# A change to a kernel

A Trainium2 kernel in raw Bass. Each change is traced through the code before it is run; then its result is given, and at the end why.

## The inputs

From the reference program:

~~~python
D_MODEL = 1024
BATCH = 1
SEQ = 128
DEPTH = 1
DEC_BATCH = 1
DEC_SEQ = 1024
PAST_LEN = 256
GRID_W = 64
MIX_WIDTH = D_MODEL
HG_WIDTH = MIX_WIDTH // 2
HG_HEAD_DIM = 128
HG_HEADS = HG_WIDTH // HG_HEAD_DIM
ATT_WIDTH = MIX_WIDTH - HG_WIDTH
HEAD_DIM = 64
N_HEADS = ATT_WIDTH // HEAD_DIM
N_KV_HEADS = 2
KV_WIDTH = N_KV_HEADS * HEAD_DIM
IN_WIDTH = 5 * HG_WIDTH + ATT_WIDTH + 2 * KV_WIDTH
D_FF = 128 * ((8 * D_MODEL // 3 + 127) // 128)
CHUNK = 16
Q_BLOCK = 128
ROPE_THETA = 10000.0
N_MOD = 9
ALPHA = (2.0 * DEPTH) ** 0.25
BETA = (8.0 * DEPTH) ** -0.25
LN_EPS = 1e-6
RMS_EPS = 1e-6
f32 = jnp.float32
kernel_name = "hymba_hgrn2_gqa_macaron_deepnorm_prefix_dit_step"
_drawn_inputs = setup_inputs
def setup_inputs(seed: int = 0) -> dict:
    key = jax.random.key(seed)
    ks = jax.random.split(key, 24)
    nrm = lambda k, shape, scale: scale * jax.random.normal(k, shape, f32)
    d = D_MODEL
    col_scale = jnp.ones((IN_WIDTH,), f32)
    col_scale = col_scale.at[HG_WIDTH:2 * HG_WIDTH].set(BETA).at[IN_WIDTH - KV_WIDTH:].set(BETA)
    return {
        "x_prompt": nrm(ks[0], (BATCH, SEQ, d), 1.0),
        "x_sample": nrm(ks[1], (DEC_BATCH, DEC_SEQ, d), 1.0),
        "cache_k": nrm(ks[2], (DEC_BATCH, DEPTH, PAST_LEN, N_KV_HEADS, HEAD_DIM), 1.0),
        "cache_v": nrm(ks[3], (DEC_BATCH, DEPTH, PAST_LEN, N_KV_HEADS, HEAD_DIM), 0.5),
        "state_hgrn_fwd": nrm(ks[4], (DEC_BATCH, DEPTH, HG_HEADS, HG_HEAD_DIM, HG_HEAD_DIM), 0.5),
        "state_hgrn_bwd": nrm(ks[5], (DEC_BATCH, DEPTH, HG_HEADS, HG_HEAD_DIM, HG_HEAD_DIM), 0.5),
        "c": nrm(ks[6], (DEC_BATCH, d), 1.0),
        "c_ctx": nrm(ks[7], (d,), 1.0),
        "w_mod": nrm(ks[8], (DEPTH, d, N_MOD * d), 0.5 * d ** -0.5),
        "b_mod": nrm(ks[9], (DEPTH, N_MOD * d), 0.02),
        "w_ffn1_in": nrm(ks[10], (DEPTH, d, 2 * D_FF), BETA * d ** -0.5),
        "w_ffn1_out": nrm(ks[11], (DEPTH, D_FF, d), BETA * D_FF ** -0.5),
        "w_ffn2_in": nrm(ks[12], (DEPTH, d, 2 * D_FF), BETA * d ** -0.5),
        "w_ffn2_out": nrm(ks[13], (DEPTH, D_FF, d), BETA * D_FF ** -0.5),
        "w_in": nrm(ks[14], (DEPTH, d, IN_WIDTH), d ** -0.5) * col_scale,
        "w_out": nrm(ks[15], (DEPTH, MIX_WIDTH, d), BETA * MIX_WIDTH ** -0.5),
        "q_norm_g": 1.0 + nrm(ks[16], (DEPTH, HEAD_DIM), 0.05),
        "k_norm_g": 1.0 + nrm(ks[17], (DEPTH, HEAD_DIM), 0.05),
        "hg_norm_g": 1.0 + nrm(ks[18], (DEPTH, HG_WIDTH), 0.05),
        "lb_logits_fwd": nrm(ks[19], (DEPTH + 1, HG_WIDTH), 0.5),
        "lb_logits_bwd": nrm(ks[20], (DEPTH + 1, HG_WIDTH), 0.5),
        "ln_g": 1.0 + nrm(ks[21], (DEPTH, 3, d), 0.05),
        "ln_b": nrm(ks[22], (DEPTH, 3, d), 0.02),
    }
def setup_inputs(seed=0):
    import zlib
    import numpy as np
    out = dict(_drawn_inputs(seed))
    spreads = {}
    factors = {'cache_k': 8.0,
     'cache_v': 8.0,
     'state_hgrn_fwd': 8.0,
     'state_hgrn_bwd': 8.0,
     'w_ffn1_in': 3.286,
     'w_ffn1_out': 3.288,
     'w_ffn2_in': 3.384,
     'w_ffn2_out': 3.376,
     'q_norm_g': 8.0,
     'hg_norm_g': 8.0}
    for name, (base, spread) in spreads.items():
        noise = np.random.default_rng([zlib.crc32(name.encode()), seed]).standard_normal(out[name].shape)
        drawn = base * np.exp(spread * noise) if base else spread * noise
        out[name] = __import__('jax').numpy.asarray(drawn.astype(out[name].dtype))
    for name, factor in factors.items():
        out[name] = (out[name] * factor).astype(out[name].dtype)
    return out
~~~

## The kernel

This version passes the check below. Parts that the changes do not touch are left out, as marked.

~~~python
from contextlib import ExitStack
import numpy as np
import concourse.bass as bass
from concourse import mybir
ALU = mybir.AluOpType
ACT = mybir.ActivationFunctionType
F32 = mybir.dt.float32
F16 = mybir.dt.float16
F32R = mybir.dt.float32r
I32 = mybir.dt.int32
AX_X = mybir.AxisListType.X
P = 128
D = 1024
KT = D // P
N_LAT, N_CTX = 1024, 128
TOK = N_LAT + N_CTX
NT = TOK // P
CTX_T = N_LAT // P
CH = 384
NCH = TOK // CH
TPC = CH // P
FF = 2816
NB = FF // P
GB = 2
NG = NB // GB
# ... lines 26 to 31 left out
GRID_W = 64
# ... lines 33 to 36 left out
FULL = 2.0 ** -14
# ... lines 38 to 51 left out
    def __init__(self, nc, base):
        self.nc, self.at = nc, base
    def __call__(self, name, shape, dt=F32):
# ... lines 55 to 60 left out
    def __init__(self, eng, sem):
        self.eng, self.sem, self.n = eng, sem, 0
# ... lines 63 to 67 left out
    def begin(self, i, per, before=0):
# ... lines 69 to 75 left out
def power_of_two(nc, link, bound, q, s, full=FULL):
    link(nc.vector.tensor_scalar(q.bitcast(I32), bound.bitcast(I32), EXPONENT, None, ALU.bitwise_and))
    link(nc.vector.tensor_scalar(q, q, TINY, full, ALU.max, ALU.mult))
    link(nc.vector.reciprocal(s, q))
def spread_max(nc, K, out, column):
    return nc.tensor.matmul(out, column.broadcast_to([P, P]), K.ident[:], start=True, stop=True)
def largest(nc, out, x):
    return nc.vector.tensor_reduce(out, x, AX_X, ALU.max, apply_absolute_value=True)
class Feed:
    def __init__(self, K, ctx, nc, tag, src, tmp, banks, scale_i, shift_i, chunks=((0, 3), (3, 6), (6, 9))):
        self.K, self.nc, self.src, self.tmp, self.banks = K, nc, src, tmp, banks
        self.scale_i, self.shift_i, self.chunks = scale_i, shift_i, chunks
        sem = lambda n: K.semaphore(f"{tag}_{n}")
        self.turned, self.affine, self.hi, self.lo = sem("turned"), sem("affine"), sem("feed_hi"), sem("feed_lo")
# ... lines 90 to 103 left out
        K, nc, nb = self.K, self.nc, len(self.banks)
# ... lines 105 to 118 left out
    def scale(self, act, chunks=None):
# ... lines 120 to 122 left out
        K, nc = self.K, self.nc
# ... lines 124 to 131 left out
class Modulation:
    ROWS = (2, 5, 8)
    ORDER = (2, 3, 4, 6, 7, 5, 8)
    STEPS = 2 * KT
# ... lines 136 to 138 left out
        self.K, self.nc = K, nc
# ... lines 140 to 143 left out
        self.row = place("gate_row", [4, 512])
# ... lines 145 to 168 left out
        K, rows1, rows2 = self.K, self.rows1, self.rows2
# ... lines 170 to 207 left out
        nc, K = self.nc, self.K
        link = Chain(gp, self.picked)
# ... lines 210 to 219 left out
        nc, K = self.nc, self.K
# ... lines 221 to 264 left out
        K = self.K
# ... lines 266 to 282 left out
        nc, K = self.nc, self.K
        self.link = link = Chain(dve, self.chain)
# ... lines 285 to 297 left out
        nc, K, link, bounds = self.nc, self.K, self.link, self.bounds
# ... lines 299 to 316 left out
        acc, factor = self.acc[:, v, :], self.silu[:, k, v:v + 1]
# ... lines 318 to 333 left out
        nc, K, M, link, bounds, ncol = self.nc, self.K, self.K.mod, self.link, self.bounds, self.ncol
# ... lines 335 to 360 left out
        nc, K, link, bounds = self.nc, self.K, self.link, self.bounds
# ... lines 362 to 368 left out
class Projections:
# ... lines 370 to 375 left out
        self.K, self.nc = K, nc
# ... lines 377 to 383 left out
        self.part = [fixed(f"ffn1_gated_{i}", [P, D], out_at + 4096 * i) for i in range(2)]
# ... lines 385 to 394 left out
        self.gate = free("ffn1_gate_rows", [P, 2, D])
        self.g = free("qk_norm_rows", [P, 2, DH])
        self.rmax, self.wmax, self.wq, self.ws, self.winv = (
            free(f"qkv_w_{n}", [P, NP]) for n in ("row_max", "max", "unit", "scale", "inverse"))
# ... lines 399 to 405 left out
        self.raw_in, self.w_max, self.w_spread, self.w_scale, self.w_hi, self.w_lo = (
            sem(n) for n in ("w_loaded", "w_max", "w_max_spread", "w_scaled", "w_hi", "w_lo"))
# ... lines 408 to 414 left out
        self.at = {part: i for i, part in enumerate(self.PARTS)}
# ... lines 416 to 443 left out
        K = self.K
# ... lines 445 to 465 left out
        nc, K, feed, W = self.nc, self.K, self.feed, self.W
# ... lines 467 to 549 left out
        nc, K, W, feed = self.nc, self.K, self.W, self.feed
# ... lines 551 to 635 left out
        nc, link = self.nc, self.link
# ... lines 637 to 646 left out
        self.link = Chain(dve, self.chain)
# ... lines 648 to 655 left out
        nc, link = self.nc, self.link
# ... lines 657 to 671 left out
        nc, link, tiles = self.nc, self.link, slice(TPC * g, TPC * (g + 1))
# ... lines 673 to 694 left out
    def rope_query(self, eng, ops, t, *steps):
# ... lines 696 to 700 left out
        for step in steps:
# ... lines 702 to 713 left out
                                              sin[:, :, s, :].unsqueeze(1).broadcast_to([P, NH, 2, DH // 4]), ALU.mult)
            else:
# ... lines 716 to 729 stand in the diff
        def stats(t):
            if t:
# ... lines 732 to 735 left out
        def unit(t):
            dve.wait_ge(self.bn, t + 1)
            dve.wait_ge(self.rstd, t + 1)
            nc.vector.tensor_scalar(Y[:, t, :], Y[:, t, :], self.mv[:, t, 0:1], self.rs[:, t:t + 1],
                                    ALU.subtract, ALU.mult).then_inc(self.z, 1)
        def squares(t):
            dve.wait_ge(self.squared, t + 1)
            nc.vector.tensor_reduce(self.ss[:, t, :], self.sq[t % 2][:].rearrange("p (h d) -> p h d", d=DH), AX_X, ALU.add).then_inc(self.summed, 1)
        rest = lambda c, *pieces: feed.rest_pieces(dve, c, *pieces)
# ... lines 745 to 752 stand in the diff
        unit(1)
        stats(2)
        gated(3)
        unit(2)
# ... lines 757 to 760 left out
        unit(3)
# ... lines 762 to 818 left out
        link = Chain(gp, self.pchain)
# ... lines 820 to 846 left out
class Attention:
# ... lines 848 to 854 left out
    def __init__(self, K, nc, banks, qkv, ring_at):
        self.K, self.nc, self.qkv = K, nc, qkv
# ... lines 857 to 859 left out
        place = Plan(nc, K.att_at)
# ... lines 861 to 876 left out
        self.s_main, self.s_tail, self.s_min, self.ex, self.inverse = (
            sem(n) for n in ("scores", "score_tails", "score_min", "exp", "inverse"))
# ... lines 879 to 904 left out
        K, qkv = self.K, self.qkv
# ... lines 906 to 1051 left out
        nc, K, NU = self.nc, self.K, self.NU
# ... lines 1053 to 1122 left out
        nc, K, NU, qkv = self.nc, self.K, self.NU, self.qkv
# ... lines 1124 to 1178 left out
        nc, qkv = self.nc, self.qkv
# ... lines 1180 to 1197 left out
class OutputSplits:
    LAST = HGH - 1
    ORDER = (4, 5, 6, 7, 0, 1, 2, LAST)
    EARLY = ORDER[:-1]
    W_POOL, O_POOL = 5, 2
    def __init__(self, K, nc, w_at):
        self.K, self.nc = K, nc
        sem = lambda n: K.semaphore(f"mixout_{n}")
        self.w = [nc.alloc_sbuf_tensor_at(f"mixout_w_{x}", [P, KT, D], F16, offset=w_at + 16384 * i) for i, x in enumerate(("hi", "lo"))]
        col = lambda a, n: K.cols[:, C_BMOD + 4 * KT + a:C_BMOD + 4 * KT + a + n]
        self.otops, self.ofac = col(0, KT), col(KT, KT)
        self.otop, self.oall, self.oq, self.os, self.bound = (col(2 * KT + i, 1) for i in range(5))
        self.w_scaled = sem("w_prescaled")
        self.w_ready, self.o_max, self.o_scale, self.w_hi, self.w_lo, self.o_hi, self.o_lo, self.last, self.last_hi, self.last_lo = (
            sem(n) for n in ("w_scaled", "o_max", "o_scaled", "w_hi", "w_lo", "o_hi", "o_lo", "last_o", "last_o_hi", "last_o_lo"))
# ... lines 1213 to 1215 left out
        self.nc.scalar.activation(dst, src, ACT.Copy, scale=factor).then_inc(done, 1)
# ... lines 1217 to 1235 left out
        K = self.K
# ... lines 1237 to 1245 left out
        K = self.K
# ... lines 1247 to 1256 left out
        K, k = self.K, self.ORDER[j]
# ... lines 1258 to 1261 left out
        K, k = self.K, self.LAST
# ... lines 1263 to 1267 left out
        K, k, c = self.K, self.LAST, 2 - n
        cols = slice(c * CH, (c + 1) * CH)
# ... lines 1270 to 1272 left out
class MixOut:
    def __init__(self, K, nc, place, banks, w_at, row_at, feed_at, res_at, affine_at):
        self.K, self.nc = K, nc
        sem = lambda n: K.semaphore(f"mixout_{n}")
        fixed = lambda name, shape, at, dt=F32: nc.alloc_sbuf_tensor_at(f"mixout_{name}", shape, dt, offset=at)
        assert w_at == MIX_W_AT
        self.split = K.split
        assert feed_at == MIX_FEED_AT
        self.gR, self.bR = fixed("residual_ln_g", [P, D], row_at), fixed("residual_ln_b", [P, D], row_at + 4096)
        tmp = [fixed(f"feed_{i}", [P, CH], feed_at + 1536 * i) for i in range(4)]
        self.st, self.mv, self.rs = place("mixout_stats", [P, 2, 6]), place("mixout_meanvar", [P, NT, 2]), place("mixout_rstd", [P, NT])
        self.half = place("mixout_minus_half", [P, 1])
        self.free_at = place.at
        self.gate = place("mixout_gate_rows", [P, 2, D])
        self.gB, self.bB = fixed("ln_g_rows", [P, D], affine_at), fixed("ln_b_rows", [P, D], affine_at + 4096)
        self.xs = [fixed(f"residual_{i}", [P, D], res_at + 4096 * i) for i in range(2)]
        self.feeds = [Feed(K, None, nc, "mixout", K.Y, tmp[0:2], banks[0:4], 7, 6, ((0, 3), (3, 6))),
                      Feed(K, None, nc, "mixout_end", K.Y, tmp[2:4], banks[4:7], 7, 6, ((6, 9),))]
        self.py = banks[4:7]
        self.rows, self.affine_rows, self.res, self.res_used = (
            sem("rows_loaded"), sem("ln_rows_loaded"), [sem("residual_even"), sem("residual_odd")], sem("residual_used"))
        self.chain, self.pchain, self.y_ready, self.y_taken = (sem(n) for n in ("chain", "pool_chain", "y_ready", "y_taken"))
        self.bn, self.rstd, self.z = sem("bn_done"), sem("rstd_done"), sem("z_done")
        self.scaled_rows, self.x2_stored = sem("ln_rows_scaled"), [sem("rows_stored"), sem("last_rows_stored")]
# ... lines 1297 to 1301 left out
        K = self.K
# ... lines 1303 to 1309 left out
        K = self.K
# ... lines 1311 to 1318 left out
        nc, K, split = self.nc, self.K, self.split
# ... lines 1320 to 1371 left out
        nc, link = self.nc, Chain(dve, self.chain)
        self.link = link
# ... lines 1374 to 1391 left out
    def gated(self, dve, t, *halves):
        for half in halves:
            u, cols = 2 * t + half, slice(half * 512, (half + 1) * 512)
# ... lines 1395 to 1407 left out
    def unit(self, dve, t):
# ... lines 1409 to 1413 left out
    def vector(self, dve, win_max, win_scale, win_lo):
        main = self.feeds[0]
        rest = lambda c, *pieces: main.rest_pieces(dve, c, *pieces)
        self.residual(dve, 0)
        for t in range(3):
            self.gated(dve, t, 0, 1)
            self.sums(dve, t)
            self.residual(dve, t + 1)
            if t < 2:
                win_max(t, t, 0)
            self.unit(dve, t)
        win_scale(0, 0)
        for c, t in ((0, 3), (1, 6)):
            self.gated(dve, t, 0, 1)
            self.sums(dve, t)
            if c == 0:
                win_lo(0, 0)
                win_scale(1, 1)
            self.residual(dve, t + 1)
            self.unit(dve, t)
            rest(c, 0, 1)
            self.gated(dve, t + 1, 0)
            rest(c, 2, 3)
            self.gated(dve, t + 1, 1)
            self.sums(dve, t + 1)
            rest(c, 4, 5)
            self.residual(dve, t + 2)
            self.unit(dve, t + 1)
            self.gated(dve, t + 2, 0)
            rest(c, 6, 7)
            if c == 0:
                win_lo(1, 1)
            self.gated(dve, t + 2, 1)
            self.sums(dve, t + 2)
            self.residual(dve, t + 3)
            if c == 0:
                dve.wait_ge(self.affine_rows, 32)
                for rows in (self.gB, self.bB):
                    self.nc.vector.tensor_scalar(rows[:], rows[:], ALPHA, None, ALU.mult).then_inc(self.scaled_rows, 1)
            self.unit(dve, t + 2)
    def pool(self, gp):
        nc, link = self.nc, Chain(gp, self.pchain)
        link(nc.gpsimd.memset(self.half[:], -0.5))
        for t in range(NT):
# ... lines 1458 to 1463 stand in the diff
    POS = {x: i for i, x in enumerate(ORDER)}
    SHARED_ROWS = 6
    def __init__(self, K, nc, tag, place, ln_i, gate_i, out_dst, res_at):
        self.K, self.nc, self.ln_i, self.gate_i, self.out_dst = K, nc, ln_i, gate_i, out_dst
        sem = lambda n: K.semaphore(f"{tag}_{n}")
        self.gate = place(f"{tag}_gate_rows", [P, 2, D])
# ... lines 1470 to 1475 left out
        self.top, self.all, self.q, self.s = (place(f"{tag}_chunk_{n}", [P, NCH]) for n in ("top", "all_max", "unit", "scale"))
        self.fac, self.row = place(f"{tag}_chunk_factor", [P, NCH, GB]), place(f"{tag}_chunk_row_max", [P, GB])
        self.oq = place(f"{tag}_last_wout_unit", [P, GB])
        fixed = lambda name, shape, at: nc.alloc_sbuf_tensor_at(f"{tag}_last_{name}", shape, F16, offset=at)
        at = place.at + 512
# ... lines 1481 to 1494 left out
        K = self.K
# ... lines 1496 to 1512 left out
        link = Chain(gp, self.pchain)
# ... lines 1514 to 1558 left out
        self.link = Chain(dve, self.chain)
        dve.wait_ge(self.rows, 32)
    def tile(self, dve, t, m, py, y_ready, y_added, done):
        nc, Y, link, c = self.nc, self.K.Y, self.link, t // TPC
        dve.wait_ge(self.merged, t + 1)
        for half in range(2):
            cols = slice(half * 512, (half + 1) * 512)
# ... lines 1566 to 1581 left out
class Pieces:
    COUNT = 2 * NT
    def __init__(self, K, nc, mix, sums_made, at):
        self.K, self.nc, self.mix, self.sums_made = K, nc, mix, sums_made
        self.piece = nc.alloc_sbuf_tensor_at("residual_piece", [P, D // 2], F32, offset=at)
        self.loaded, self.multiplied, self.made, self.stored = (K.semaphore(f"residual_piece_{n}") for n in ("loaded", "multiplied", "made", "stored"))
# ... lines 1588 to 1602 left out
    def affine(self, gp, *numbers):
        for n in numbers:
            cols = slice(n % 2 * (D // 2), (n % 2 + 1) * (D // 2))
# ... lines 1606 to 1610 left out
class Quarters:
    HALF, WIDE, KH = TOK // 2, TOK // 4, KT // 2
    ORDER = ((1, 0), (1, 1), (2, 0), (2, 1), (6, 0), (6, 1), (5, 0), (7, 0), (5, 1), (7, 1), (4, 0), (3, 0), (4, 1), (3, 1))
    PER = len(ORDER)
    POOL_PER_K = 17
    def __init__(self, K, nc, tag, first_block, blocks, spots, staging_at, parts_at):
        self.K, self.nc, self.first_block, self.blocks = K, nc, first_block, blocks
        sem = lambda n: K.semaphore(f"{tag}_{n}")
        fixed = lambda name, shape, at, dt=F32: nc.alloc_sbuf_tensor_at(f"{tag}_{name}", shape, dt, offset=at)
        unit = 4 * self.WIDE
        spots = [a + unit * i for a, b in spots for i in range((b - a) // unit)]
        assert len(spots) >= 34, len(spots)
        spots = iter(spots)
        self.S = {j: [[None] * self.KH, [None] * self.KH] for j in (1, 2, 3, 4)}
        for k in range(self.KH):
            for j in (1, 2, 3, 4):
                for a, x in enumerate(("hi", "lo")):
                    self.S[j][a][k] = fixed(f"a_sum_{j}_{x}_{k}", [P, self.HALF], next(spots), F16)
        self.x1 = [fixed(f"first_product_{c}", [P, self.WIDE], next(spots)) for c in range(2)]
        self.staged = fixed("w_sums", [P, 3, self.KH * P], staging_at)
        self.tmp = [fixed(f"a_sum_tmp_{i}", [P, self.HALF], staging_at + 4 * self.HALF * i) for i in range(3)]
        self.parts = [[fixed(f"w_sums_{s}_{x}", [P, 3, self.KH * P], parts_at + 6144 * s + 3072 * i, F16) for i, x in enumerate(("hi", "lo"))]
                      for s in range(2)]
        self.made, self.summed, self.w_summed, self.w_hi = sem("a_sums"), sem("a_sum_steps"), sem("w_sums_made"), sem("w_sums_hi")
        self.w_chain = sem("w_sum_steps")
        self.products, self.copied, self.joined, self.silu_1, self.silu_2, self.gated = (
            sem(n) for n in ("products", "copied", "joined", "silu_first_half", "silu_second_half", "gated"))
        self.at = {pc: i for i, pc in enumerate(self.ORDER)}
# ... lines 1639 to 1642 left out
    def done(self, blk, p, c):
        return self.PER * self.number(blk) + self.at[p, c] + 1
    def sums(self, gp, fed, rows_done):
        nc, K, H, n = self.nc, self.K, self.HALF, 0
        t0, t1, t2 = (t[:] for t in self.tmp)
        hi, lo = K.A
        def link(ins):
            nonlocal n
            n += 1
            ins.then_inc(self.summed, 1)
            gp.wait_ge(self.summed, n)
# ... lines 1654 to 1690 left out
    def operands(self, p, c, k, a, win, parts):
        K, KH = self.K, self.KH
        first, second = slice(c * self.WIDE, (c + 1) * self.WIDE), slice(self.HALF + c * self.WIDE, self.HALF + (c + 1) * self.WIDE)
        part = lambda j: parts[:, j, k * P:(k + 1) * P]
# ... lines 1695 to 1703 left out
def ffn_phase(nc, K, place, banks, tag, w_in, w_out, unit_i, first=False, out_dst=None):
    with ExitStack() as ctx:
# ... lines 1706 to 1711 left out
        spare_at = place.at
# ... lines 1713 to 1715 left out
        oraw = [place(f"{tag}_wout_raw_{s}", [P, D]) for s in range(GB)]
        hf = [place(f"{tag}_h_{x}", [P, GB, TOK]) for x in ("even", "odd")]
# ... lines 1718 to 1723 stand in the diff
        hrow = place(f"{tag}_h_row_max", [P, GB])
        htop, hall, hq, hs = (place(f"{tag}_h_{n}", [P, 1]) for n in ("top", "all_max", "unit", "scale"))
# ... lines 1726 to 1738 stand in the diff
            pieces = Pieces(K, nc, mix, quarters.made, spare_at + 6144)
        pa, pu, py = banks[0:2], banks[2:4], banks[4:7]
        h_all, w_all = banks[7][:, 0:P], [banks[7][:, P:2 * P], banks[7][:, 2 * P:3 * P]]
        raw_in = [sem("win_loaded_even"), sem("win_loaded_odd")]
        w_max, w_spread, w_scale, in_hi, in_lo = (sem(n) for n in ("win_max", "win_max_spread", "win_scaled", "win_hi", "win_lo"))
        out_in = [sem("wout_loaded_even"), sem("wout_loaded_odd")]
        o_scale, out_hi, out_lo = sem("wout_scaled"), sem("wout_hi"), sem("wout_lo")
        au, silu, hprod, h_hi, h_lo = sem("au_ready"), sem("silu_done"), sem("h_done"), sem("h_hi"), sem("h_lo")
        h_max, h_spread, h_scale = sem("h_max"), sem("h_max_spread"), sem("h_scaled")
        y_ready, y_added, chain = sem("y_ready"), sem("y_added"), sem("chain")
# ... lines 1749 to 1751 left out
        UPG = GB * NCH
        HPG = 2 * NT
        plain = lambda i: START if quarters and i == NG - 1 else i
        @block.sync
        def _(sp):
# ... lines 1757 to 1780 left out
            def first_group(i):
                done = Modulation.STEPS * (i - 1)
# ... lines 1783 to 1868 left out
        def _(pe):
            def up(i, b, c, piece=None, n=None):
# ... lines 1871 to 1879 left out
                for half, bank in ((0, pa[s]), (1, pu[s])):
                    n = 0
                    for k in range(KT):
                        if piece is not None and k % 2 == 0:
                            piece(half * KT // 2 + k // 2)
                        for w, a in PASSES:
                            last = nc.tensor.matmul(bank[:, 0:CH], win[b][w][:, half, k, :],
                                                    K.A[a][:, k, c * CH:(c + 1) * CH],
# ... lines 1888 to 1890 left out
            def spread_win(blk, par):
                pe.wait_ge(w_max, blk + 1)
                pe.wait_ge(w_scale, blk)
                spread_max(nc, K, w_all[par], rmax[:, par:par + 1]).then_inc(w_spread, 1)
            def spread_h(i):
# ... lines 1896 to 1901 stand in the diff
                    down_tile(i, t, bank_free)
            def last_tile(kind, t):
                i, pos = {"eighth": NG - 2, "last": NG - 1}[kind], end.POS[kind, t]
                pe.wait_ge(h_lo, i * UPG + GB * (t // TPC + 1))
                hid, w_o, v = (h, wout, 0) if i < NG - 1 else (end.h, end.wout, int(t == CTX_T))
                for half in range(2):
                    m, n = 2 * pos + half, 0
                    pe.wait_ge(y_added, (NG - 2) * HPG + m + 1)
# ... lines 1910 to 1916 left out
            def down_tile(i, t, bank_free=None):
                pe.wait_ge(h_lo, i * UPG + GB * (t // TPC + 1))
                for half in range(2):
                    m = 2 * t + half
                    if m == 2 and bank_free is not None:
                        bank_free()
                    pe.wait_ge(y_added, i * HPG + m + 1)
                    n = 0
                    for b in range(GB):
                        for a, w in PASSES:
                            last = nc.tensor.matmul(py[m % 3], h[a][:, b, t * P:(t + 1) * P],
                                                    wout[w][:, b, 0, half * 512:(half + 1) * 512],
                                                    start=(n == 0), stop=(n == 3 * GB - 1))
                            n += 1
                    last.then_inc(y_ready, 1)
# ... lines 1932 to 1975 left out
            def quarter_group(i):
                b0, b1 = i * GB, i * GB + 1
                products(b0, *quarters.ORDER[0:4])
                spread_h(i - 1)
                spread_win(b1, 1)
                products(b0, *quarters.ORDER[4:])
                pe.wait_ge(h_scale, i)
                pe.wait_ge(w_scale, i * GB + 2)
# ... lines 1984 to 1994 stand in the diff
                spread_win(i * GB + 1, 1)
                up(i, 0, 1, n=1)
                up(i, 1, 0, n=2)
                pe.wait_ge(out_lo, NB - GB)
                last_tile("eighth", 0)
                spread_chunk(0)
# ... lines 2001 to 2003 left out
                pe.wait_ge(out_lo, NB)
                last_tile("last", 0)
                last_tile("eighth", 3)
                spread_chunk(1)
                last_tile("last", 1)
                last_tile("eighth", 4)
                last_tile("last", 2)
                last_tile("eighth", 5)
                last_tile("last", 3)
                up(i, 0, 2, n=4)
                last_tile("last", 4)
                last_tile("last", 5)
# ... lines 2016 to 2020 left out
                last_tile("last", 6)
                last_tile("last", 7)
                last_tile("last", 8)
# ... lines 2024 to 2050 left out
            def first_group(i):
# ... lines 2052 to 2063 left out
                if 2 <= i <= 8:
                    if mod.ORDER[i - 2] in mod.ROWS:
                        row = mod.ROWS.index(mod.ORDER[i - 2])
                        bank_free = lambda: pe.wait_ge(mod.row_copied, row + 1)
                        pe.wait_ge(y_added, (i - 1) * HPG + 3)
# ... lines 2069 to 2073 left out
                if i == 9:
                    pe.wait_ge(y_added, (i - 1) * HPG + 3)
                    qkv.spread(pe)
                    bank_free = lambda: pe.wait_ge(qkv.w_scale, 1)
# ... lines 2078 to 2083 stand in the diff
                opening_group()
                for i in range(1, NG):
                    first_group(i)
            else:
                mix.tensor(pe, lambda blk: spread_win(1, 1) if blk else spread_first())
                for n, (b, c) in enumerate(OPEN_ORDER):
                    mix.wait_columns(pe, c)
                    up(0, b, c, (lambda k: mix.turn_last(pe, k)) if n == 1 else None, n=n)
                    if n == 3:
                        pe.wait_ge(w_scale, 2)
                        spread_win(2, 0)
                for i in range(1, START):
                    group(i)
                for i in range(START, NG - 1):
# ... lines 2098 to 2106 stand in the diff
            def win_hi(blk, par):
                act.wait_ge(w_scale, blk + 1)
# ... lines 2109 to 2113 left out
                nc.scalar.activation(win[par][0][:], wraw[par][:], ACT.Copy, scale=ws[:, par:par + 1]).then_inc(in_hi, 1)
                if q:
                    nc.scalar.activation(q.parts[par][0][:], q.staged[:], ACT.Copy, scale=ws[:, par:par + 1]).then_inc(q.w_hi, 1)
# ... lines 2117 to 2121 left out
            def hidden_hi(i, par):
                act.wait_ge(h_scale, i + 1)
                for c in range(NCH):
                    for b in range(GB):
                        nc.scalar.activation(h[0][:, b, c * CH:(c + 1) * CH], hf[par][:, b, c * CH:(c + 1) * CH], ACT.Copy,
                                             scale=hfac[:, b:b + 1]).then_inc(h_hi, 1)
            def gate(i, b, c, n=None):
                s = (b * NCH + c if n is None else n) % 2
                u = plain(i) * UPG + (b * NCH + c if n is None else n)
                act.wait_ge(au, u + 1)
                act.wait_ge(hprod, u + 1)
# ... lines 2133 to 2138 stand in the diff
                win_hi(i * GB + 1, 1)
                gate(i, 0, 1)
                gate(i, 0, 2)
                if row is not None:
                    mod.copy_row(act, row)
                if weights:
                    qkv.weights_hi(act)
                if not last:
                    win_hi(i * GB + 2, 0)
# ... lines 2148 to 2154 stand in the diff
                act.wait_ge(q.products, q.done(blk, (1, 6, 7)[j - 1], c))
                if j == 1:
# ... lines 2157 to 2161 left out
                else:
                    act.wait_ge(h_lo, i * UPG - UPG)
# ... lines 2164 to 2179 left out
            def quarter_group(i):
# ... lines 2181 to 2199 left out
                copy(i, 1, 3, 0)
                wout_hi(i)
# ... lines 2202 to 2212 stand in the diff
                win_hi(i * GB + 1, 1)
                gate(i, 0, 1, n=1)
                wout_hi(i, end.wout)
                gate(i, 1, 0, n=2)
                chunk_hi(0)
                gate(i, 1, 1, n=3)
                chunk_hi(1)
# ... lines 2220 to 2254 left out
            else:
# ... lines 2256 to 2274 left out
                gate(0, 0, 2, n=3)
                win_hi(2, 0)
                gate(0, 1, 1, n=4)
                wout_hi(0)
                gate(0, 1, 2, n=5)
                for i in range(1, START):
                    group(i, i % 2)
                for i in range(START, NG - 1):
# ... lines 2283 to 2289 stand in the diff
        def _(dve):
            dve.sem_inc(hprod, 2)
            dve.sem_inc(y_added, 3)
            link = LoopChain(dve, chain)
            def win_max(blk, par, n):
                dve.wait_ge(raw_in[par], n * 32 + 32)
                largest(nc, rmax[:, par:par + 1], wraw[par][:].rearrange("p s k n -> p (s k n)")).then_inc(w_max, 1)
# ... lines 2297 to 2352 left out
            def hidden_max(i):
                link(nc.vector.tensor_reduce(hrow[:], hmax[:], AX_X, ALU.max))
                link(nc.vector.tensor_tensor(hrow[:], hrow[:], oq[:], ALU.mult))
                nc.vector.tensor_reduce(htop[:], hrow[:], AX_X, ALU.max).then_inc(h_max, 1)
            def hidden_scale(i, last=False):
                dve.wait_ge(h_spread, i + 1)
                if not last:
                    dve.wait_ge(w_spread, i * GB + (GB + 2))
                link(nc.vector.tensor_reduce(hall[:], h_all, AX_X, ALU.max))
                power_of_two(nc, link, hall[:], hq[:], hs[:])
                nc.vector.tensor_scalar(hfac[:], oq[:], hs[:], None, ALU.mult).then_inc(h_scale, 1)
                dve.wait_ge(h_scale, i + 1)
            def hidden_lo(i, par):
                for c in range(NCH):
                    for b in range(GB):
                        at = slice(c * CH, (c + 1) * CH)
                        dve.wait_ge(h_hi, i * UPG + (c * GB + b + 1))
                        nc.vector.scalar_tensor_tensor(h[1][:, b, at], hf[par][:, b, at], hfac[:, b:b + 1], h[0][:, b, at],
                                                       ALU.mult, ALU.subtract).then_inc(h_lo, 1)
            def add(i, t, fresh=False):
                for half in range(2):
                    m = 2 * t + half
                    dst = Y[:, t, half * 512:(half + 1) * 512]
                    dve.wait_ge(y_ready, i * HPG + m + 1)
                    if fresh:
                        ins = nc.vector.tensor_scalar(dst, py[m % 3], hq[:], None, ALU.mult)
                    else:
                        ins = nc.vector.scalar_tensor_tensor(dst, py[m % 3], hq[:], dst, ALU.mult, ALU.add)
                    ins.then_inc(y_added, 1)
# ... lines 2382 to 2387 stand in the diff
                if at is not None and at:
# ... lines 2389 to 2392 left out
                dve.wait_ge(h_lo, i * UPG - UPG)
                product(i, par, 0, 0)
                hidden_scale(i - 1)
# ... lines 2396 to 2409 left out
                for t in range(NT):
# ... lines 2411 to 2415 left out
                    if brackets and t % 2 == 0 and t:
                        dve.wait_ge(y_added, (i - 1) * HPG + t + 3)
# ... lines 2418 to 2422 left out
                if late == 1:
# ... lines 2424 to 2429 stand in the diff
                if brackets:
                    dve.wait_ge(y_added, i * HPG + 3)
# ... lines 2432 to 2446 stand in the diff
                dve.wait_ge(q.products, q.done(blk, (2, 3, 5)[j - 1], c))
                dve.wait_ge(q.copied, 6 * n + 2 * j - 1 + c)
                at = (j - 2) * q.HALF + c * WIDE
                dst = q.x1[c][:] if j == 1 else hf[i % 2][:, b, at:at + WIDE]
                nc.vector.scalar_tensor_tensor(dst, pu[c][:, 0:WIDE], winv[:, b:b + 1], dst, ALU.mult, ALU.add).then_inc(q.joined, 1)
            def gate_second(i, b, c):
                q, n = quarters, quarters.number(i * GB + b)
                dst = hf[i % 2][:, b, q.HALF + c * q.WIDE:q.HALF + (c + 1) * q.WIDE]
# ... lines 2455 to 2474 left out
            def quarter_group(i):
# ... lines 2476 to 2512 left out
                gate_second(i, 1, 1)
# ... lines 2514 to 2535 stand in the diff
                        m = 2 * end.POS["eighth", t] + half
                        dst = Y[:, t, half * 512:(half + 1) * 512]
                        dve.wait_ge(y_ready, (NG - 2) * HPG + m + 1)
                        nc.vector.scalar_tensor_tensor(dst, py[m % 3], hq[:], dst, ALU.mult, ALU.add).then_inc(y_added, 1)
            def last_group(i):
                tile = lambda t: end.tile(dve, t, 2 * end.POS["last", t], py, y_ready, y_added, (NG - 2) * HPG)
                row = lambda t: end.finish_row(dve, t)
                dve.wait_ge(end.gates, 32)
                dve.wait_ge(out_lo, NB - GB)
# ... lines 2545 to 2629 left out
            if mod:
                opening_group()
                for i in range(1, NG):
                    group(i, i % 2, i, fresh=i == 1, last=i == NG - 1, at=Modulation.STEPS * (i - 1) if i <= 8 else None, late=i - 8 if i in (8, 9) else None,
                          brackets=i == NG - 1)
            else:
# ... lines 2636 to 2651 left out
                hidden_max(0)
                win_max(3, 1, 1)
                for i in range(1, START):
                    group(i, i % 2, i, fresh=i == 1, rows=i == 1)
                for i in range(START, NG - 1):
# ... lines 2657 to 2665 stand in the diff
            if mod:
                mod.constants(gp)
# ... lines 2668 to 2685 left out
def hgrn_phase(nc, K, place, banks):
    with ExitStack() as ctx:
        sem = lambda n: K.semaphore(f"scan_{n}")
        raw, rmax = K.scan_raw, K.scan_rmax
        W = [[place(f"scan_w_{s}_{x}", [P, KT, P], F16) for x in ("hi", "lo")] for s in range(5)]
        wmax, wq = place("scan_w_max", [P, 5]), place("scan_w_unit", [P, 5])
        ws, winv = ([place(f"scan_w_{n}_{i}", [P, 5]) for i in range(2)] for n in ("scale", "inverse"))
# ... lines 2693 to 2702 left out
        place.at = MIX_W_AT
# ... lines 2704 to 2731 left out
        w_max, w_stored, w_spread, w_scale = sem("w_max"), sem("w_max_stored"), sem("w_max_loaded"), sem("w_scaled")
# ... lines 2733 to 2759 left out
        class Tail:
# ... lines 2761 to 2788 left out
            def last_out(self, dve, *parts):
                h = HGH - 1
                for n, c in enumerate(parts):
                    u, cols = ring_at[h, "norm", c], slice(c * CH, (c + 1) * CH)
# ... lines 2793 to 2798 left out
        K.tail, split_out, root_s = Tail(), K.split, sem("last_root")
# ... lines 2800 to 2811 left out
            def spread_max(n, late):
                done = 2 * (n - 1) + late
                a, b = (4, 5) if late else (0, 4)
                sp.wait_ge(w_max, done + 1)
                if done:
                    sp.wait_ge(w_spread, 16 * done)
                flat = K.spread[a:b, :].rearrange("j p -> (j p)")
                sp.dma_start(flat.rearrange("(p j) -> p j", j=b - a), rmax[:, a:b]).then_inc(w_stored, 16)
                sp.wait_ge(w_stored, 16 * (done + 1))
                sp.dma_start(spread[:, a * P:b * P], flat.unsqueeze(0).broadcast_to([P, (b - a) * P])).then_inc(w_spread, 16)
# ... lines 2822 to 3428 left out
    row = (n // GRID_W).astype(np.float32)[:, None] * inv
# ... lines 3430 to 3514 left out
~~~

## The check

Each version is built for the chip and then run in the instruction-level simulator with its race detector on. The run must end, and the outputs must be finite and agree with the reference within bounds. A version can fail by a data race, a semaphore race, a deadlock, NaN or inf, wrong values, a read of memory that it has not written, or a refusal by the build. The simulator fills memory that was never written with NaN and refuses most reads of bytes that still belong to an earlier tile. The race detector takes semaphore waits and drains, with what follows from them, as order. Queue order serves between TensorE's matmuls and transposes, except in the row-tile case below; on another engine it does not order a compute instruction's write after an earlier compute instruction's read, whatever the distance. It also counts as data races, when nothing orders them, two engines on one PSUM bank and 32-partition quadrant, reads included; two matmuls from different row tiles of one tiling mode into one bank and quadrant; and two Pool instructions in which different Q7 cores both read or both write the same 16 partitions, the cores being counted from each operand's start partition. A wait on an engine's compute instruction covers its earlier compute instructions. Most reads of SBUF or PSUM bytes last written under another tensor's name are refused, padding included.

## Change 1, to the kernel above

~~~diff
--- before.py
+++ after.py
@@ -716,14 +716,14 @@
                 twice = lambda y: heads(y[:]).unsqueeze(2).broadcast_to([P, NH, 2, DH])
                 ins = ops.tensor_tensor(self.qd[t % 2][:], twice(A), twice(B), ALU.add)
             ins.then_inc(self.q_steps, 1)
-    def vector(self, dve, py, hq, y_ready, y_added, done, att):
+    def vector(self, dve, py, units, y_ready, y_added, done, second_low, last_scale, last_low, att):
         nc, K, Y, feed, link = self.nc, self.K, self.K.Y, self.feed, self.link
         def gated(t):
             part, v = self.part[t % 2], int(t == CTX_T)
             for half in range(2):
                 m, cols = 2 * t + half, slice(half * 512, (half + 1) * 512)
                 dve.wait_ge(y_ready, done + m + 1)
-                nc.vector.scalar_tensor_tensor(part[:, cols], py[m % 3], hq, self.gate[:, v, cols], ALU.mult, ALU.mult).then_inc(y_added, 1)
+                nc.vector.scalar_tensor_tensor(part[:, cols], py[m % 3], units[:, t // TPC:t // TPC + 1], self.gate[:, v, cols], ALU.mult, ALU.mult).then_inc(y_added, 1)
             dve.wait_ge(y_added, done + 2 * t + 5)
             dve.wait_ge(self.res_used, t + 1)
             link(nc.vector.tensor_tensor(Y[:, t, :], Y[:, t, :], part[:], ALU.add))
@@ -745,8 +745,11 @@
         keys = lambda g, *steps: self.rope_keys(dve, g, *steps)
         gated(0)
         stats(0)
+        second_low()
+        last_scale()
         gated(1)
         unit(0)
+        last_low()
         feed.rest(dve, 0)
         stats(1)
         gated(2)
@@ -1458,6 +1461,12 @@
             gp.wait_ge(self.bn, t + 1)
             link(nc.gpsimd.tensor_scalar(self.rs[:, t:t + 1], self.mv[:, t, 1:2], EPS, None, ALU.add))
             nc.gpsimd.tensor_tensor(self.rs[:, t:t + 1], self.rs[:, t:t + 1], self.half[:], ALU.pow).then_inc(self.rstd, 1)
+class Chunks:
+    def __init__(self, nc, tag, at, oq, h):
+        self.oq, self.h = oq, h
+        shapes = [(n, [P, NCH]) for n in ("top", "all_max", "unit", "scale")] + [("factor", [P, NCH, GB]), ("row_max", [P, GB])]
+        self.top, self.all, self.q, self.s, self.fac, self.row = (
+            nc.alloc_sbuf_tensor_at(f"{tag}_chunk_{n}", shape, F32, offset=at + 32 * i + 8) for i, (n, shape) in enumerate(shapes))
 class Ending:
     ORDER = (("eighth", 0), ("eighth", 1), ("eighth", 2), ("last", 0), ("eighth", 3), ("last", 1), ("eighth", 4), ("last", 2), ("eighth", 5),
              ("last", 3), ("last", 4), ("last", 5), ("eighth", 6), ("eighth", 7), ("eighth", 8), ("last", 6), ("last", 7), ("last", 8))
@@ -1718,6 +1727,7 @@
         odd_at = place.at - 4 * GB * TOK
         h = [place(f"{tag}_h_{x}", [P, GB, TOK], F16) for x in ("hi", "lo")]
         sa = [place(f"{tag}_silu_{i}", [P, CH]) for i in range(2)]
+        small_at = place.at
         rmax, wmax, wq, ws, winv = (place(f"{tag}_win_{n}", [P, 2]) for n in ("row_max", "max", "unit", "scale", "inverse"))
         omax, oq, os_ = (place(f"{tag}_wout_{n}", [P, GB]) for n in ("max", "unit", "scale"))
         hmax = place(f"{tag}_h_max", [P, GB, NCH])
@@ -1726,13 +1736,14 @@
         hfac = place(f"{tag}_h_factor", [P, GB])
         mod = qkv = att = end = mix = quarters = pieces = None
         if first:
+            chunk = Chunks(nc, tag, small_at, oq, h)
             mod = Modulation(K, nc, place, banks)
             place.at = max(place.at, mod.ring_at + 49152)
             K.h_at = odd_at + 4 * GB * TOK
             qkv = Projections(K, nc, banks, mod.ring_at, odd_at, out_at)
             att = Attention(K, nc, banks, qkv, mod.ring_at)
         else:
-            end = Ending(K, nc, tag, place, 2, 8, out_dst, spare_at)
+            chunk = end = Ending(K, nc, tag, place, 2, 8, out_dst, spare_at)
             mix = MixOut(K, nc, place, banks, wout_at, odd_at, odd_at + 4 * GB * TOK, end.gated_at, end.gated_at - 8192)
             quarters = Quarters(K, nc, tag, GB * START, GB * (NG - 1 - START), ((end.gated_at + 12288, end.gated_at + 16384), (end.rows_at, end.rows_at + 8192),
                                                               (mix.free_at + 16384, nc.sbuf_usable_end), (mix.free_at, mix.free_at + 8192), (mix.free_at + 8192, mix.free_at + 16384)), spare_at, end.gated_at)
@@ -1896,6 +1907,11 @@
                 pe.wait_ge(h_max, i + 1)
                 pe.wait_ge(w_scale, min(i * GB + GB + 1, NB) if mod else i * GB + (GB + 1))
                 spread_max(nc, K, h_all, htop[:]).then_inc(h_spread, 1)
+            def spread_chunk(c):
+                pe.wait_ge(h_max, NG + c)
+                pe.wait_ge(h_scale, NG - 1 + c)
+                pe.wait_ge(w_scale, NB)
+                spread_max(nc, K, h_all, chunk.top[:, c:c + 1]).then_inc(h_spread, 1)
             def down(i, bank_free=None):
                 pe.wait_ge(out_lo, i * GB + GB)
                 for t in range(NT):
@@ -1984,11 +2000,6 @@
                 spread_win(i * GB + 2, 0)
                 down(i - 1)
                 products(b1, *quarters.ORDER)
-            def spread_chunk(c):
-                pe.wait_ge(h_max, NG + c)
-                pe.wait_ge(h_scale, NG - 1 + c)
-                pe.wait_ge(w_scale, NB)
-                spread_max(nc, K, h_all, end.top[:, c:c + 1]).then_inc(h_spread, 1)
             def last_group(i):
                 up(i, 0, 0, n=0)
                 spread_h(i - 1)
@@ -2078,6 +2089,8 @@
                 down(i - 1, bank_free)
                 for c in range(NCH):
                     up(i, 1, c)
+                    if last and c:
+                        spread_chunk(c - 1)
             if mod:
                 mod.first_products(pe, spread_first)
                 mod.first_spread(pe)
@@ -2098,9 +2111,12 @@
                     quarter_group(i)
                 last_group(NG - 1)
             if mod:
-                spread_h(NG - 1)
+                def final_tile(t):
+                    if t == 1:
+                        spread_chunk(2)
+                    down_tile(NG - 1, t)
                 pe.wait_ge(out_lo, NB)
-                qkv.tensor(pe, lambda t: down_tile(NG - 1, t), att)
+                qkv.tensor(pe, final_tile, att)
                 att.tensor(pe)
         @block.scalar
         def _(act):
@@ -2133,6 +2149,11 @@
                 if quarters and i == NG - 1 and n is not None and n < 2:
                     act.wait_ge(quarters.gated, 4 * quarters.blocks)
                 nc.scalar.activation(sa[s][:], pa[s][:, 0:CH], ACT.Silu, scale=winv[:, b:b + 1]).then_inc(silu, 1)
+            def chunk_hi(c):
+                act.wait_ge(h_scale, NG + c)
+                for b in range(GB):
+                    nc.scalar.activation(chunk.h[0][:, b, c * CH:(c + 1) * CH], hf[0][:, b, c * CH:(c + 1) * CH], ACT.Copy,
+                                         scale=chunk.fac[:, c, b:b + 1]).then_inc(h_hi, 1)
             def group(i, par, last=False, row=None, weights=False):
                 gate(i, 0, 0)
                 hidden_hi(i - 1, 1 - par)
@@ -2148,7 +2169,12 @@
                 gate(i, 1, 0)
                 wout_hi(i)
                 gate(i, 1, 1)
+                if last:
+                    chunk_hi(0)
                 gate(i, 1, 2)
+                if last:
+                    chunk_hi(1)
+                    chunk_hi(2)
             def copy(i, b, j, c):
                 q, blk = quarters, i * GB + b
                 n, WIDE = q.number(blk), q.WIDE
@@ -2202,11 +2228,6 @@
                 copy(i, 1, 3, 1)
                 silu_second(i, 1, 0)
                 silu_second(i, 1, 1)
-            def chunk_hi(c):
-                act.wait_ge(h_scale, NG + c)
-                for b in range(GB):
-                    nc.scalar.activation(end.h[0][:, b, c * CH:(c + 1) * CH], hf[0][:, b, c * CH:(c + 1) * CH], ACT.Copy,
-                                         scale=end.fac[:, c, b:b + 1]).then_inc(h_hi, 1)
             def last_group(i):
                 gate(i, 0, 0, n=0)
                 hidden_hi(i - 1, 1)
@@ -2283,7 +2304,6 @@
                     quarter_group(i)
                 last_group(NG - 1)
             if mod:
-                hidden_hi(NG - 1, 0)
                 qkv.scalar(act, att)
                 att.scalar(act)
         @block.vector
@@ -2382,6 +2402,22 @@
             def steps(a, b):
                 for n in range(a, b):
                     mod.step(dve, n)
+            def chunk_max(c):
+                link(nc.vector.tensor_tensor(chunk.row[:], hmax[:, :, c], chunk.oq[:], ALU.mult))
+                nc.vector.tensor_reduce(chunk.top[:, c:c + 1], chunk.row[:], AX_X, ALU.max).then_inc(h_max, 1)
+                dve.wait_ge(h_max, NG + c)
+            def chunk_scale(c):
+                dve.wait_ge(h_spread, NG + c)
+                link(nc.vector.tensor_reduce(chunk.all[:, c:c + 1], h_all, AX_X, ALU.max))
+                power_of_two(nc, link, chunk.all[:, c:c + 1], chunk.q[:, c:c + 1], chunk.s[:, c:c + 1])
+                nc.vector.tensor_scalar(chunk.fac[:, c, :], chunk.oq[:], chunk.s[:, c:c + 1], None, ALU.mult).then_inc(h_scale, 1)
+                dve.wait_ge(h_scale, NG + c)
+            def chunk_lo(i, c):
+                for b in range(GB):
+                    at = slice(c * CH, (c + 1) * CH)
+                    dve.wait_ge(h_hi, i * UPG + (c * GB + b + 1))
+                    nc.vector.scalar_tensor_tensor(chunk.h[1][:, b, at], hf[0][:, b, at], chunk.fac[:, c, b:b + 1], chunk.h[0][:, b, at],
+                                                   ALU.mult, ALU.subtract).then_inc(h_lo, 1)
             def group(i, par, n, fresh=False, last=False, at=None, late=None, brackets=False, rows=False):
                 if not last:
                     win_max(i * GB + 2, 0, n + 1)
@@ -2424,6 +2460,8 @@
                     qkv.weights_lo(dve)
                 wout_scale(i)
                 product(i, par, 1, 0)
+                if last:
+                    chunk_max(0)
                 wout_lo(i)
                 if more:
                     steps(at + 9, at + 11)
@@ -2432,15 +2470,25 @@
                     qkv.bracket(dve, 4)
                     qkv.bracket(dve, 5)
                 product(i, par, 1, 1)
+                if last:
+                    chunk_max(1)
+                    chunk_scale(0)
                 if not last:
                     win_max(i * GB + 3, 1, n + 1)
                 if more:
                     steps(at + 11, at + 13)
                 if brackets:
                     qkv.bracket(dve, 6)
+                if last:
+                    chunk_lo(i, 0)
+                if brackets:
                     qkv.bracket(dve, 7)
                 product(i, par, 1, 2)
-                hidden_max(i)
+                if not last:
+                    hidden_max(i)
+                    return
+                chunk_max(2)
+                chunk_scale(1)
             def join(i, b, j, c):
                 q, blk = quarters, i * GB + b
                 n, WIDE = q.number(blk), q.WIDE
@@ -2514,22 +2562,6 @@
                 gate_first(i, 1, 1)
                 hidden_rows(i, 1)
                 hidden_max(i)
-            def chunk_max(c):
-                link(nc.vector.tensor_tensor(end.row[:], hmax[:, :, c], end.oq[:], ALU.mult))
-                nc.vector.tensor_reduce(end.top[:, c:c + 1], end.row[:], AX_X, ALU.max).then_inc(h_max, 1)
-                dve.wait_ge(h_max, NG + c)
-            def chunk_scale(c):
-                dve.wait_ge(h_spread, NG + c)
-                link(nc.vector.tensor_reduce(end.all[:, c:c + 1], h_all, AX_X, ALU.max))
-                power_of_two(nc, link, end.all[:, c:c + 1], end.q[:, c:c + 1], end.s[:, c:c + 1])
-                nc.vector.tensor_scalar(end.fac[:, c, :], end.oq[:], end.s[:, c:c + 1], None, ALU.mult).then_inc(h_scale, 1)
-                dve.wait_ge(h_scale, NG + c)
-            def chunk_lo(i, c):
-                for b in range(GB):
-                    at = slice(c * CH, (c + 1) * CH)
-                    dve.wait_ge(h_hi, i * UPG + (c * GB + b + 1))
-                    nc.vector.scalar_tensor_tensor(end.h[1][:, b, at], hf[0][:, b, at], end.fac[:, c, b:b + 1], end.h[0][:, b, at],
-                                                   ALU.mult, ALU.subtract).then_inc(h_lo, 1)
             def last_adds(*tiles):
                 for t in tiles:
                     for half in range(2):
@@ -2657,9 +2689,7 @@
                     quarter_group(i)
                 last_group(NG - 1)
             if mod:
-                hidden_scale(NG - 1, last=True)
-                hidden_lo(NG - 1, 0)
-                qkv.vector(dve, py, hq[:], y_ready, y_added, (NG - 1) * HPG, att)
+                qkv.vector(dve, py, chunk.q, y_ready, y_added, (NG - 1) * HPG, lambda: chunk_lo(NG - 1, 1), lambda: chunk_scale(2), lambda: chunk_lo(NG - 1, 2), att)
                 att.vector(dve)
         @block.gpsimd
         def _(gp):
~~~

### Trace

1. The diff, hunk by hunk.
- `qkv.vector`: takes `units` and three callbacks; `gated` reads `units[:, t // TPC:t // TPC + 1]` in place of `hq`.
- Its tile order: `second_low()` and `last_scale()` after `stats(0)`, `last_low()` after `unit(0)`.
- `class Chunks`: six fp32 tensors at `at + 32 * i + 8`.
- `small_at = place.at`, just before `rmax`; `chunk = Chunks(...)` in the first phase, `chunk = end` in the other.
- PE: `spread_chunk` moved up; called after `up(i, 1, 1)` and `up(i, 1, 2)`, and before tile 1 in `final_tile`; `spread_h(NG - 1)` removed.
- ACT: `chunk_hi` moved up; three calls in the last group; `hidden_hi(NG - 1, 0)` removed.
- DVE: `chunk_max`, `chunk_scale`, `chunk_lo` moved up; calls in the last group; `hidden_max`, `hidden_scale` and `hidden_lo` removed for group NG-1.

2. Constants: NB = 22, GB = 2, NG = 11, NCH = 3, UPG = 6, HPG = 18. The last group is i = 10, with `par` = 0, so `hf[0]` is the right source for the `chunk_*` helpers.

3. Do the semaphore counts meet? `hidden_max(0..9)` leaves `h_max` at 10. `chunk_max(c)` makes 11, 12, 13 and waits for `NG + c`. `spread_h(0..9)` leaves `h_spread` at 10, then 11, 12, 13; `chunk_scale(c)` waits for 11 + c. `hidden_scale(9)`, in `group(10)`, leaves `h_scale` at 10; `spread_chunk(c)` waits for 10 + c, so h_all is rewritten only after its last reader. `chunk_hi(c)` waits for 11 + c. All agree. `w_scale` ≥ 22 is reached, since the last group's weights are all scaled before product(1,0).

4. Can the last group deadlock? PE runs up(1,0), up(1,1), spread 0, up(1,2), spread 1. DVE runs product(1,0), `chunk_max(0)`, product(1,1), `chunk_max(1)`, `chunk_scale(0)`, `chunk_lo(0)`, product(1,2), `chunk_max(2)`, `chunk_scale(1)`. ACT runs gate(1,1), `chunk_hi(0)`, gate(1,2), `chunk_hi(1)`, `chunk_hi(2)`. Spread 0 needs only `chunk_max(0)`, which follows product(1,0). Spread 1 needs `chunk_max(1)` and `h_scale` 11, both earlier in the DVE order than product(1,2). `chunk_lo(0)` waits for `h_hi` 61 and 62, which `chunk_hi(0)` gives before gate(1,2). No cycle.

5. The tail. DVE `gated(0)` needs PE tile 0, which waits for `h_lo` ≥ 10·6 + 2 = 62, met by `chunk_lo(0)`. `chunk_lo(1)` needs `h_hi` 63 and 64 from `chunk_hi(1)`, after `h_scale` 12. `chunk_scale(2)` needs `h_spread` 13, which PE issues when it reaches `t == 1`, needing `h_max` 13 and `h_scale` 12, both met. `chunk_hi(2)` then gets 13 and `chunk_lo(2)` its `h_hi` 65 and 66. Tile 3 waits for 64 and tile 6 for 66. The body of `qkv.tensor` is left out; from the printed waits the tail closes, provided nothing between its tiles 0 and 1 waits for later DVE work.

6. Is h overwritten while `down(9)` reads it? `down(9)` precedes up(10,1,c) on PE and so precedes spread 0. `chunk_hi(0)` waits for `h_scale` 11, which follows `h_spread` 11, whose wait covers earlier PE instructions. The writes of `h[1]` follow `h_hi`. Ordered.

7. Same-engine hazards on DVE. `chunk_max` links its product, then waits for its reduce, so `chunk.row` is free when rewritten. `chunk_scale` links each step and waits for its factor. `hmax` is read right after `product`, whose body is left out, so its own wait is not visible. `oq` comes from `wout_scale`, called earlier in the group; its body is left out too.

8. Values: chunk c is scaled by `chunk.fac[:, c, b]`, and its tiles t = 3c..3c+2 are multiplied by `chunk.q[:, c]`. The removed single `hq` no longer has a reader for group 10. Consistent. Each `units` slice is a [P, 1] SBUF scalar beside one PSUM input, legal for VectorE.

9. PE's `last` in `first_group` is not shown to be bound; its opening lines are left out. The same holds for the calls that pass `last` to ACT's `group`. Both stay open without a finding.

10. Where do the Chunks tensors lie, relative to `small_at`? The stride suggests that the plan rounds each small tensor to 32 bytes; its lines are left out. On that reading the slots are rmax 0, wmax 32, wq 64, ws 96, winv 128, omax 160, oq 192, each holding 8 live bytes. Chunks: top 8..20, all_max 40..52, unit 72..84, scale 104..116, factor 136..160, row_max 168..176. The bare bytes are disjoint; factor just fits its 24 bytes. So by data alone nothing is clobbered.

11. Does ownership by name also stay disjoint? The check refuses most reads of bytes last written under another tensor's name, "padding included". All six new tensors live in the padding of other tensors. Padded to 32 from their own starts, row_max covers 168..200 and scale covers 104..136: the first reaches `oq` at 192..200, the second `winv` at 128..136. Counted by whole 32-byte slots instead, factor shares `winv`'s slot and scale shares `ws`'s.

12. Are the owners still read after those writes? Yes. `chunk_max(0)` writes `chunk.row`. `chunk_max(1)` then reads `chunk.oq[:]`, and `chunk_scale(0)` reads it again for the factor. `chunk_scale(0)` writes scale and factor; after that come product(1,2) on DVE and `gate(i, 1, 2)` on ACT. The gate's `scale=winv[:, b:b + 1]` reads `winv`, written long before by the weight scaling. Under either form of padding one of these reads meets bytes claimed by a Chunks tensor: `oq` at `chunk_max(1)`, or `winv` at gate(1,2). Only if padding is ignored do the accesses stay apart.

13. Could the small owners instead reclaim the chunk bytes? `if not last: win_max(...)` stops the later weight maxima, and `wout_scale(10)` runs before `chunk_max(0)`. So that direction does not arise. In the other phase `chunk = end` uses `place` slots of its own and is unaffected.

14. PSUM: the new spreads write h_all in bank 7. The only printed readers are DVE reductions, ordered by `h_scale` and `w_scale`. `chunk_scale(2)` precedes `unit(0)`, so waits on `z` cover it. Closes on the printed lines.

15. Weighing. Counts, order and arithmetic close on the printed lines. The weak place is the placement at `at + 32 * i + 8`, in the padding of `winv` and `omax` beside `oq`, while `oq` and `winv` are still read. By the check's rule on padding, those reads are likely to be refused in the last group of the first phase. The extent given to padding is not printed, so a pass stays possible. Forecast: a refused read of bytes taken by another tensor.

Verdict before the run: it reads memory that it has not written, or goes out of bounds (chance of passing: 45 in 100).

### Result

The version was refused by the build.

~~~text
AssertionError: SBUF tensor ffn1_chunk_top_100 offset=156552 not aligned to 32
  line 3509, in program: ffn_phase(nc, K, Plan(nc, phase), banks, "ffn1", K.w1_in, K.w1_out, 0, first=True)
  line 1739, in ffn_phase: chunk = Chunks(nc, tag, small_at, oq, h)
  line 1468, in __init__: self.top, self.all, self.q, self.s, self.fac, self.row = (
  line 1469, in <genexpr>: nc.alloc_sbuf_tensor_at(f"{tag}_chunk_{n}", shape, F32, offset=at + 32 * i + 8) for i, (n, shape) in enumerate(shapes))
~~~

## Trying a fix

The build stops at the first Chunks tensor: `ffn1_chunk_top` has offset=156552, which is not a multiple of 32. With `i` = 0 the expression `at + 32 * i + 8` makes `small_at` 156544, which is 32 · 4892. The added 8 sets off the refusal and would misalign all six tensors alike. Dropping the 8 would put them on `rmax` to `omax`. A repair needs 18 floats for top, all_max, unit, scale and factor; `hrow` can serve as the row, since its last reader precedes `h_max` 10. Aligned starts also imply that each two-float weight tensor takes at least 32 bytes. Declaring those tensors eight floats wide and slicing them gives the space under their owners' names, which also removes the padding question of step 11 and leaves later addresses unmoved.

~~~diff
--- before.py
+++ after.py
@@ -1464,8 +1464,8 @@
 class Chunks:
     def __init__(self, nc, tag, at, oq, h):
-        self.oq, self.h = oq, h
-        shapes = [(n, [P, NCH]) for n in ("top", "all_max", "unit", "scale")] + [("factor", [P, NCH, GB]), ("row_max", [P, GB])]
-        self.top, self.all, self.q, self.s, self.fac, self.row = (
-            nc.alloc_sbuf_tensor_at(f"{tag}_chunk_{n}", shape, F32, offset=at + 32 * i + 8) for i, (n, shape) in enumerate(shapes))
+        self.oq, self.row, self.h = oq, at[-1], h
+        self.top, self.all = at[0][:, 2:2 + NCH], at[0][:, 2 + NCH:2 + 2 * NCH]
+        self.q, self.s = at[1][:, 2:2 + NCH], at[1][:, 2 + NCH:2 + 2 * NCH]
+        self.fac = at[2][:, 2:2 + NCH * GB].rearrange("p (c b) -> p c b", b=GB)
 class Ending:
     ORDER = (("eighth", 0), ("eighth", 1), ("eighth", 2), ("last", 0), ("eighth", 3), ("last", 1), ("eighth", 4), ("last", 2), ("eighth", 5),
@@ -1728,6 +1728,6 @@
         h = [place(f"{tag}_h_{x}", [P, GB, TOK], F16) for x in ("hi", "lo")]
         sa = [place(f"{tag}_silu_{i}", [P, CH]) for i in range(2)]
-        small_at = place.at
-        rmax, wmax, wq, ws, winv = (place(f"{tag}_win_{n}", [P, 2]) for n in ("row_max", "max", "unit", "scale", "inverse"))
+        small = [place(f"{tag}_win_{n}", [P, 8]) for n in ("row_max", "max", "unit", "scale", "inverse")]
+        rmax, wmax, wq, ws, winv = (x[:, 0:2] for x in small)
         omax, oq, os_ = (place(f"{tag}_wout_{n}", [P, GB]) for n in ("max", "unit", "scale"))
         hmax = place(f"{tag}_h_max", [P, GB, NCH])
@@ -1737,5 +1737,5 @@
         mod = qkv = att = end = mix = quarters = pieces = None
         if first:
-            chunk = Chunks(nc, tag, small_at, oq, h)
+            chunk = Chunks(nc, tag, small + [hrow], oq, h)
             mod = Modulation(K, nc, place, banks)
             place.at = max(place.at, mod.ring_at + 49152)
~~~

Every offset now comes from the plan, and 32-byte tensors should fill the slots that the 8-byte ones took, so alignment and space close. The live columns are disjoint. `hrow` is last read before `h_max` 10, which `hidden_scale(9)` reaches through the spread before `chunk_max(0)`. New risks are left-out uses of the five names that want a tensor and not a slice, and faults that the refusal hid: `last` in `first_group`, or the order inside `qkv.tensor`. A pass is somewhat likelier than not. Chance of passing: 60 in 100.

The patched version passed the check.

The pass confirms that the build takes the wide window tensors, that they fit, and that the faults feared in the forecast do not show; the patched version was not run on a chip. The patch cures the fault for the check and keeps the per-chunk scaling. It gives up the separate row tensor: `hrow` serves in its place. That the slot widths leave later addresses unmoved rests on the left-out lines of the plan.

## Why change 1 failed

The rule that decides the case, that a fixed SBUF allocation made as this kernel calls `alloc_sbuf_tensor_at` starts at a multiple of 32, comes from the message. The Trainium skill's page "SBUF — State Buffer" asks only that an operand start at a multiple of its element size, and the refused offset is divisible by 4, so the allocator is the stricter of the two. Before the change the small tensors from `rmax` to `oq` came from `place`, and the build accepted the starts it gave.

On a chip. The build refuses this version, so no program exists and nothing reaches a chip.

The trace in hindsight. Step 10 went wrong. From `at + 32 * i + 8`, quoted in step 1, it derived the starts 8, 40, 72, 104, 136 and 168, and tested them only for overlap. It never asked whether the builder accepts those starts, though it supposed slots rounded to 32 bytes, a grid that the printed `+ 8` leaves.

Step 15 named the right line but the wrong failure: it built the forecast on steps 11 and 12, on how far padding extends, with a read of `oq` or `winv` refused at run time. No run reached them, since the allocation fails earlier, so that fault is neither shown nor excluded. The patched version does not raise the question: its chunk values are slices of the window tensors, and the row is `hrow`, so no separate names lie in their padding. The counts in steps 3 to 5 agree with the printed code, and the patched version, which leaves them as they were, passed.

To carry over. When a change places SBUF tensors at hand-computed offsets, reduce each offset modulo 32 before looking at overlap or ownership; packing into another tensor's padding is better done as a view of a widened tensor than as a new allocation.
